# A change to a kernel

A Trainium2 kernel in raw Bass. Each change is traced through the code before it is run; then its result is given, and at the end why.

## The inputs

From the reference program:

~~~python
D_MODEL = 1024
BATCH = 1
SEQ = 1024
DEPTH = 2
DEC_BATCH = 8
DEC_SEQ = 16
PAST_LEN = 1024
CHUNK = 64
N_MIXERS = 2
N_ATT_LAYERS = (DEPTH + 1) // 2
N_MLP_LAYERS = DEPTH // 2
N_HEADS = 8
QK_NOPE_DIM = 128
QK_ROPE_DIM = 64
V_HEAD_DIM = 128
Q_LORA_RANK = 384
KV_LORA_RANK = 256
ROPE_THETA = 10000.0
Q_BLOCK = 128
SGU_CHUNK = 128
SGU_WIDTH = D_MODEL
SGU_GROUPS = 8
SGU_GROUP_DIM = SGU_WIDTH // SGU_GROUPS
D_FF = 4 * D_MODEL
EPS = 1e-6
kernel_name = 'hybrid_mla_chunkmlp_streaming_step'
_drawn_inputs = setup_inputs
def setup_inputs(seed: int = 0) -> dict:
    key = jax.random.key(seed)
    ks = iter(jax.random.split(key, 48))
    def nrm(shape, scale):
        return jax.random.normal(next(ks), shape, jnp.float32) * scale
    def gain(shape):
        return 1.0 + nrm(shape, 0.05)
    NA, NB = N_ATT_LAYERS, N_MLP_LAYERS
    return {
        'x_prompt': nrm((BATCH, SEQ, D_MODEL), 1.0),
        'x_sample': nrm((DEC_BATCH, DEC_SEQ, D_MODEL), 1.0),
        'cache_ckv': nrm((NA, DEC_BATCH, PAST_LEN, KV_LORA_RANK), 1.0),
        'cache_kpe': nrm((NA, DEC_BATCH, PAST_LEN, QK_ROPE_DIM), 1.0),
        'c_prompt': nrm((BATCH, D_MODEL), 1.0),
        'c_sample': nrm((DEC_BATCH, D_MODEL), 1.0),
        'ada_w': nrm((DEPTH, D_MODEL, 6 * D_MODEL), 0.5 * D_MODEL ** -0.5),
        'ada_b': nrm((DEPTH, 6 * D_MODEL), 0.02),
        'norm1_g': gain((DEPTH, D_MODEL)),
        'norm2_g': gain((DEPTH, D_MODEL)),
        'ffn_w1': nrm((DEPTH, D_MODEL, D_FF), D_MODEL ** -0.5),
        'ffn_w2': nrm((DEPTH, D_FF, D_MODEL), D_FF ** -0.5),
        'mla_w_in': nrm((NA, D_MODEL, Q_LORA_RANK + KV_LORA_RANK + QK_ROPE_DIM), D_MODEL ** -0.5),
        'mla_g_qa': gain((NA, Q_LORA_RANK)),
        'mla_g_kva': gain((NA, KV_LORA_RANK)),
        'mla_w_q_up': nrm((NA, Q_LORA_RANK, N_HEADS * (QK_NOPE_DIM + QK_ROPE_DIM)), Q_LORA_RANK ** -0.5),
        'mla_w_uk': nrm((NA, KV_LORA_RANK, N_HEADS, QK_NOPE_DIM), KV_LORA_RANK ** -0.5),
        'mla_w_uv': nrm((NA, KV_LORA_RANK, N_HEADS, V_HEAD_DIM), KV_LORA_RANK ** -0.5),
        'mla_g_qn': gain((NA, QK_NOPE_DIM)),
        'mla_g_qr': gain((NA, QK_ROPE_DIM)),
        'mla_g_kn': gain((NA, QK_NOPE_DIM)),
        'mla_g_kr': gain((NA, QK_ROPE_DIM)),
        'mla_w_o': nrm((NA, N_HEADS * V_HEAD_DIM, D_MODEL), (N_HEADS * V_HEAD_DIM) ** -0.5),
        'cm_w_in': nrm((NB, D_MODEL, 2 * SGU_WIDTH), D_MODEL ** -0.5),
        'cm_g_v': gain((NB, SGU_WIDTH)),
        'cm_w_s': nrm((NB, SGU_GROUPS, SGU_CHUNK, SGU_CHUNK), SGU_CHUNK ** -0.5),
        'cm_b_s': gain((NB, SGU_GROUPS, SGU_CHUNK)),
        'cm_w_o': nrm((NB, SGU_WIDTH, D_MODEL), SGU_WIDTH ** -0.5),
    }
def setup_inputs(seed=0):
    import zlib
    import numpy as np
    out = dict(_drawn_inputs(seed))
    spreads = {}
    factors = {'cache_ckv': 3.66,
     'cache_kpe': 6.95,
     'mla_g_qa': 8.0,
     'mla_g_qn': 8.0,
     'mla_g_qr': 8.0,
     'mla_g_kn': 8.0,
     'cm_b_s': 5.901}
    for name, (base, spread) in spreads.items():
        noise = np.random.default_rng([zlib.crc32(name.encode()), seed]).standard_normal(out[name].shape)
        drawn = base * np.exp(spread * noise) if base else spread * noise
        out[name] = __import__('jax').numpy.asarray(drawn.astype(out[name].dtype))
    for name, factor in factors.items():
        out[name] = (out[name] * factor).astype(out[name].dtype)
    return out
~~~

## The kernel

This version passes the check below. Parts that the changes do not touch are left out, as marked.

~~~python
from contextlib import ExitStack
import numpy as np
import concourse.bass as bass
from concourse import mybir
F32 = mybir.dt.float32
F32R = mybir.dt.float32r
BF16 = mybir.dt.bfloat16
ALU = mybir.AluOpType
ACT = mybir.ActivationFunctionType
AX = mybir.AxisListType
P = 128
D = 1024
# ... lines 13 to 68 left out
def mm3(pe, out, a_hi, a_lo, b_hi, b_lo, first, last, go_on=False):
# ... lines 70 to 476 left out
    PAIRS = H // 2
# ... lines 478 to 489 left out
    before = [sum(len(c) for c in chunks[:n]) for n in range(N + 1)]
# ... lines 491 to 1009 left out
        for half in range(2):
# ... lines 1011 to 1639 left out
GN = NTOK // 4
GK = KT // 2
FFS = FT // 2
SLABS = FT // 4
PAIRS = TT // 2
LAST = SLABS - 1
N_TAB = 3
CHUNKS = (2, 3, 0, 1)
A11, A12, A21, A22 = range(4)
S1, S2, S4 = range(4, 7)
S3 = A21
P1, P2, P3, P4, P5, P6, P7 = range(7)
X, Y = range(2)
HB11, HT1, HT2, HB21, HT3, HT4, HB22 = range(7)
HB12 = HT3
H_FACTORS = {P1: (A11, HB11), P2: (A12, HB21), P3: (S4, HB22), P4: (A22, HT4),
             P5: (S1, HT1), P6: (S2, HT2), P7: (S3, HT3)}
H_ORDER = (P1, P5, P6, P2, P7, P4, P3)
UNITS = 2 * len(H_ORDER)
HI0, LO0 = (HB11, HB21, HB22, HT1, HT3, HT2, HT4), (HB11, HT1, HT3, HT2, HB21, HT4, HB22)
HI1, LO1 = (HB11, HB21, HT1, HT2, HB22, HT3, HT4), (HB11, HT1, HT2, HB21, HT3, HT4, HB22)
SEEN = SEQ - 3 * GN
B11, B12, B21, B22 = range(4)
T1, T2, T4 = range(4, 7)
T3 = B12
# ... lines 1665 to 1679 stand in the diff
def s_place(a, n):
    m = n - STEPS * a.layer
    return m % 3, 32 * (m // 3 + 1) + a.layer * 32 * ((STEPS + 2 - m % 3) // 3)
def token_parts(t):
    parts, n = [], t * P
    while n < (t + 1) * P:
        block = n // GN
        end = min((t + 1) * P, (block + 1) * GN)
        parts.append((block // 2, block % 2, n - block * GN, n - t * P, end - n))
        n = end
    return parts
class Counts:
    def __init__(self, ph):
        sem, sems = ph.sem, ph.sems
        self.w1_in, self.w1_sum, self.w1_hi_ready, self.w1_ready = (
            sems("w1_in", 2), sem("w1_sum"), sem("w1_hi_ready"), sem("w1_ready"))
        self.hid_ready, self.snap, self.c21_ready = sem("hid_ready"), sem("snap"), sem("c21_ready")
        self.hid_read, self.sq_ready = sem("hid_read"), sem("sq_ready")
        self.piece_stored = [sems(f"piece_stored{par}", 2) for par in range(2)]
        self.w2_in, self.w2_sum, self.w2_hi_ready, self.w2_ready = (
            sems("w2_in", 2), sem("w2_sum"), sem("w2_hi_ready"), sem("w2_ready"))
        self.sum_ready, self.sums_stored = sem("sum_ready"), sem("sums_stored")
        self.s_in, self.s_hi_ready, self.s_ready = sems("s_in", 3), sem("s_hi_ready"), sem("s_ready")
        self.s8_in, self.s8_hi_ready, self.s8_ready = sem("s8_in"), sem("s8_hi_ready"), sem("s8_ready")
        self.f_ready, self.taken, self.read, self.added = sem("f_ready"), sem("taken"), sem("read"), sem("added")
        self.gates_in, self.scaled, self.stored = sem("gates_in"), sem("scaled"), sems("stored", PAIRS + 1)
class Half:
    def __init__(self, nc, ph, layer, counts):
# ... lines 1708 to 1745 left out
        self.piece = [[sb(f"piece{par}{i}", kb, [P, 2, 2, GN]) for i, kb in enumerate(kbs)]
                      for par, kbs in enumerate(((192, 196.5), (201, 154)))]
# ... lines 1748 to 1766 left out
        self.tmp = [sb(f"tmp{i}", kb, [P, 512]) for i, kb in enumerate((144, 176, 184, 204))]
# ... lines 1768 to 1785 left out
def s_slot(q, r, slot, e):
    if slot >= 4:
        return r[:, e, slot - 4, :]
    f, side = slot % 2, slot // 2
    return q[:, e, f, side * P:(side + 1) * P]
def s_slots(q, slot):
    f, side = slot % 2, slot // 2
    return q[:, :, f, side * P:(side + 1) * P]
# ... lines 1794 to 1852 left out
class Pair:
    def __init__(self, a, off, m=None):
        self.layer, self.off, self.m, self.par = a.layer, off, m, off % 2
        self.first, self.last = m is None and off == 0, m is None and off == FFS - 1
# ... lines 1857 to 1864 left out
    def piece_free(self):
        return self.times() + 16 * self.par * (self.layer + 1)
# ... lines 1867 to 1869 left out
    return i.count(UNITS, 2 * H_ORDER.index(product) + g + 1)
def hid_reads(i, n):
    return i.count(3, n if i.first else 3 + n, 3)
def c21_takes(i, n):
    return i.count(1, n if i.first else 1 + n, 1)
def mlp_stages(nc, psum, io, ident, c_silu, first):
    layer_io = ((io["x"], io["x_mid"]), (io["x_mid"], io["y"]))
    mixT = io["mixT"].rearrange("k p n -> p k n")
    w1_pairs = [io["w1"][l].rearrange("(i f) p k n -> i p f (k n)", f=2) for l in range(2)]
    w2_pairs = [io["w2"][l].rearrange("(i f) p d -> i p f d", f=2) for l in range(2)]
    hid = io["hid"]
    hid_slabs = hid.rearrange("(s f) p n -> s p f n", f=4)
    hid_sums = io["hid_sums"]
    hid_sum_slabs = hid_sums.rearrange("(s e) p j r n -> s j p e (r n)", e=2)
    hid_8 = io["hid_8"]
    hid_8_slabs = hid_8.rearrange("(s e) p n -> s p e n", e=2)
    def bank(product, g):
        return {P5: 2, P3: 2, P2: 4}.get(product, 6) + g
    def o_bank_of(product, j):
        return {P5: 4, P3: 4, P2: 2}.get(product, 0) + j % 2
    def slabs_of(a):
        return range(SLABS * a.layer, SLABS * (a.layer + 1))
    def steps_of(a):
        return range(STEPS * a.layer, STEPS * (a.layer + 1))
# ... lines 1894 to 1902 stand in the diff
        power_set = ph.sem("power_set")
        @block.sync
        def _(sp):
            def load_m(a, t):
                if t >= 2:
                    sp.wait_ge(a.m_ready, t - 1)
                if a.layer == 1:
                    sp.wait_ge(g.gT_stored, 16 * (t + 1))
                elif t == SAMPLE:
                    sp.wait_ge(a.sample_stored, 16)
                sp.dma_start(a.m[:, t % 2], mixT[:, :, tokens(t)]).then_inc(a.m_in[t % 2], 16)
            def load_x(a, t):
                if t >= 2:
                    sp.wait_ge(a.xn_ready, t - 1)
                    sp.wait_ge(a.x_stored[t % 2], 16 * (t // 2))
                sp.dma_start(a.x[t % 2][:], layer_io[a.layer][0][t]).then_inc(a.x_in[t % 2], 16)
            def store_x(a, t):
                sp.wait_ge(a.x_ready, t + 1)
                sp.dma_start(layer_io[a.layer][1][t], a.x[t % 2][:]).then_inc(a.x_stored[t % 2], 16)
            def load_wo(a, k):
                n = len(a.w_raw)
                if k >= n:
                    sp.wait_ge(a.wo_ready, k - n + 1)
                sp.dma_start(a.w_raw[k % n][:], io[f"w_o{a.layer}"][k]).then_inc(a.wo_in[k % n], 16)
            def load_w1(a, i, ahead):
                par = (i.par + ahead) % 2
                sp.dma_start(a.w_q[par][:].rearrange("p (f s) n -> p f (s n)", f=2), w1_pairs[a.layer][i.index(1, ahead)]
                             ).then_inc(a.c.w1_in[par], 16)
            def store_piece(a, i, f):
# ... lines 1932 to 1935 left out
                sp.dma_start(hid[i.index(2, f)], a.piece[i.par][f][:].rearrange("p a b n -> p (a b n)")
                             ).then_inc(a.c.piece_stored[i.par][f], 16)
# ... lines 1938 to 1950 left out
            def hidden_stored(a, i):
                for par in range(2):
                    for f in range(2):
                        sp.wait_ge(a.c.piece_stored[par][f], pieces_done(a, par, i % SLABS + 1))
                sp.wait_ge(a.c.sums_stored, 64 * 2 * (i + 1) + 1)
            def load_s(a, n):
# ... lines 1957 to 1959 left out
                if n % STEPS >= 3:
# ... lines 1961 to 1973 left out
            def project_steps(a):
# ... lines 1975 to 1993 left out
                for f in range(2):
                    sp.sem_inc(a.c.piece_stored[1][f], 16)
            def hidden_steps(a):
# ... lines 1997 to 2006 left out
                sp.wait_ge(a.c.hid_ready, unit_done(i, P5, 0))
                load_w2(a, slab, 1)
                for n, product in enumerate((P6, P2, P7)):
# ... lines 2010 to 2017 left out
            def output_steps(a):
                for i in slabs_of(a):
# ... lines 2020 to 2033 left out
                    for j in range(PAIRS):
                        n = PAIRS * i + j
                        if n % STEPS + 3 < STEPS:
# ... lines 2037 to 2043 left out
            def load_gate_x(t):
                if t >= 3:
                    sp.wait_ge(g.hT_raw, 2 * (t - 2))
                sp.wait_ge(*tile_stored(first, t))
                sp.dma_start(g.x[t % 3][:], io["x_mid"][t]).then_inc(g.x_in[t % 3], 16)
            def store_gT(t):
                sp.wait_ge(g.gT_ready, 2 * t + 2)
                sp.dma_start(mixT[:, :, tokens(t)], g.gT[:]).then_inc(g.gT_stored, 16)
            def wait_stored(a):
                for t in range(0, TT, 2):
                    sp.wait_ge(*tile_stored(a, t))
            a = first
            sp.sem_inc(a.c.sums_stored, 1)
            project_steps(a)
            hidden_steps(a)
            output_steps(a)
            last = LAST * PAIRS
            sp.wait_ge(a.c.f_ready, pair_end(last + 1))
            load_w(3)
            load_gate_x(0)
            load_gate_x(1)
            sp.wait_ge(a.c.f_ready, pair_end(last + 2))
            load_w(4)
            sp.wait_ge(a.c.f_ready, pair_end(last + 3))
            load_w(5)
# ... lines 2069 to 2075 stand in the diff
            sp.dma_start(g.ws[:, 0], io["w_sT"]).then_inc(g.ws_in, 16)
            sp.dma_start(g.bs[:, 0, :], io["b_sT"]).then_inc(g.const_in, 16)
            for b in range(NB):
                sp.dma_start(g.bs[b * TS:(b + 1) * TS, 1, :], io["b_sT"][0:TS, :]).then_inc(g.const_in, 16)
            sp.dma_start(g.g_v[:], io["cm_g_v"].partition_broadcast(P)).then_inc(g.const_in, 16)
            sp.wait_ge(g.ws_zero, 1)
            for b in range(NB):
                rows = slice(b * TS, (b + 1) * TS)
                sp.dma_start(g.ws[rows, 1, :, rows], io["w_sT"][0:TS, :, 0:TS]).then_inc(g.blocks_in, 16)
            load_w(12)
            load_w(13)
            load_gate_x(2)
            load_w(14)
            load_w(15)
            a = second
            for t in range(2, TT):
                if t + 1 < TT:
                    load_gate_x(t + 1)
                if t == SAMPLE - 1:
                    sp.wait_ge(g.h_ready, SAMPLE)
                    load_table(sp, g.scale_t, io["mod"], 1, SCALE1, SAMPLE, g.stab_in)
                    load_table(sp, g.shift_t, io["mod"], 1, SHIFT1, SAMPLE, g.stab_in)
                    sp.wait_ge(g.hT_raw, 2 * 7)
                    load_m(a, 0)
                    sp.wait_ge(g.hT_raw, 2 * 8)
# ... lines 2101 to 2130 left out
        def _(act):
# ... lines 2132 to 2148 left out
            def take_hT(a, t):
                for half in range(2):
                    act.wait_ge(a.hT_raw, 2 * t + half + 1)
                    turned = psum[:, half, :].rearrange("p (k n) -> p k n", k=GK)
                    for grp, side, to, of, n in token_parts(t):
                        slot = (HB21, HB22)[side] if half else (HB11, HB12)[side]
# ... lines 2155 to 2172 left out
            def w1_hi_q(a, i, ahead, side):
                par = (i.par + ahead) % 2
                if side == 0:
                    act.wait_ge(a.c.w1_in[par], i.times(ahead) + 16)
                else:
                    act.wait_ge(a.c.w1_sum, i.count(4, 4 * ahead + 1))
                part = slice(2 * side, 2 * side + 2)
                act.activation(a.w_qhi[par][:, part, :], a.w_q[par][:, part, :], ACT.Copy).then_inc(a.c.w1_hi_ready, 1)
            def w1_hi_r(a, i, ahead):
                par = (i.par + ahead) % 2
                act.wait_ge(a.c.w1_sum, i.count(4, 4 * ahead + 4))
                act.activation(a.w_rhi[par][:], a.w_r[par][:], ACT.Copy).then_inc(a.c.w1_hi_ready, 1)
            def take_hidden(a, i, product, grp):
                out = {P1: a.snap_p1, P6: a.snap_u2, P7: a.snap_u3}[product]
                act.wait_ge(a.c.hid_ready, unit_done(i, product, grp))
                act.activation(out[:, grp, :], psum[:, bank(product, grp), 0:GN], ACT.Copy).then_inc(a.c.snap, 1)
            def take_c21(a, i, grps):
                act.wait_ge(a.c.hid_ready, unit_done(i, P4, grps[-1]))
                if not i.first:
                    act.wait_ge(a.c.piece_stored[i.par][1], i.piece_free())
                act.activation(a.piece[i.par][1][:, grps[0]:grps[-1] + 1, X, :],
                               psum[:, bank(P4, grps[0]):bank(P4, grps[-1]) + 1, 0:GN], ACT.Copy).then_inc(a.c.c21_ready, 1)
            def hidden_step(a, i):
                for grp in range(2):
                    take_hidden(a, i, P1, grp)
                for grp in range(2):
                    take_hidden(a, i, P6, grp)
# ... lines 2200 to 2204 left out
                for grp in range(2):
                    take_hidden(a, i, P7, grp)
                if i.last:
                    slab, n = SLABS * a.layer, STEPS * a.layer
# ... lines 2209 to 2216 left out
            def first_hidden(a):
                i = Pair(a, 0)
                take_hT(a, SAMPLE - 1)
                take_hidden(a, i, P1, 0)
                squares(a, SAMPLE)
                split_h(a, 1, HB11)
                take_hidden(a, i, P6, 0)
                split_h(a, 1, HB21)
                take_hidden(a, i, P7, 0)
# ... lines 2226 to 2229 left out
                take_hidden(a, i, P1, 1)
# ... lines 2231 to 2233 left out
                take_hidden(a, i, P6, 1)
                w1_hi_q(a, i, 1, 0)
                w1_hi_q(a, i, 1, 1)
                take_hidden(a, i, P7, 1)
# ... lines 2238 to 2240 left out
                u, q = w2_unit(i, e), 2 * i + e
                if half == 0:
                    act.wait_ge(a.c.w2_sum, 4 * q + 2)
                else:
                    act.wait_ge(a.c.w2_in[e], 16 * (i + 1))
                part = slice(2 * half, 2 * half + 2)
                act.activation(a.w_qhi[u][:, part, :], a.w_q[u][:, part, :], ACT.Copy).then_inc(a.c.w2_hi_ready, 1)
            def w2_hi_r(a, i, e):
                u, q = w2_unit(i, e), 2 * i + e
                act.wait_ge(a.c.w2_sum, 4 * q + 4)
                act.activation(a.w_rhi[u][:], a.w_r[u][:], ACT.Copy).then_inc(a.c.w2_hi_ready, 1)
            def w2_hi(a, i, e):
                w2_hi_q(a, i, e, 0)
                w2_hi_q(a, i, e, 1)
                w2_hi_r(a, i, e)
            def s_hi_q(a, n):
                act.wait_ge(a.c.s_in[s_place(a, n)[0]], s_place(a, n)[1])
                r = s_place(a, n)[0]
                act.activation(a.s_qhi[r][:], a.s_q[r][:], ACT.Copy).then_inc(a.c.s_hi_ready, 1)
            def s_hi_r(a, n):
                act.wait_ge(a.c.s_in[s_place(a, n)[0]], s_place(a, n)[1])
                r = s_place(a, n)[0]
                act.activation(a.s_rhi[r][:], a.s_r[r][:], ACT.Copy).then_inc(a.c.s_hi_ready, 1)
            def s8_hi(a, i):
                act.wait_ge(a.c.s8_in, 32 * (i + 1))
# ... lines 2266 to 2298 stand in the diff
                        s8_hi(a, i)
                    if not last and j == 3:
# ... lines 2301 to 2307 stand in the diff
                    if not last and j == 1:
                        w2_hi_r(a, i + 1, 0)
                    if last:
                        extra(j, 2)
            def project_steps(a, start):
                i = Pair(a, 0)
                for slot in range(start, TT):
                    if slot + 1 < TT:
                        split_m(a, slot + 1)
                    if slot >= 1:
                        squares(a, slot - 1)
                    if slot >= 2:
                        take_hT(a, slot - 2)
                    if slot == 6:
                        for part in (HB11, HB21, HB22):
                            split_h(a, 0, part)
                    if slot == 7:
                        split_h(a, 0, HT1)
                        split_h(a, 0, HT3)
                        act.wait_ge(a.m_ready, TT)
                        w1_hi_q(a, i, 0, 0)
                        w1_hi_q(a, i, 0, 1)
                    if slot == 8:
                        split_h(a, 0, HT2)
                        split_h(a, 0, HT4)
# ... lines 2333 to 2340 left out
                act.wait_ge(g.x_in[t % 3], gate_x_loads(t))
                junk = g.early_junk
                if t >= 2:
                    act.wait_ge(g.rstd_ready, t - 1)
                    act.wait_ge(g.vss_ready, max(t - 1, 2))
                    junk = g.junk
                if t >= 1:
                    act.wait_ge(g.ss_ready, t)
                act.activation(junk[:], g.x[t % 3][:], ACT.Square, accum_out=g.ss[:, t % 2:t % 2 + 1]).then_inc(g.ss_ready, 1)
            def split_w(n):
                act.wait_ge(g.raw_in[n % 4], 16 * (n // 4 + 1))
                half, k = n // KT, n % KT
                act.activation(g.w_hi[half][k][:], g.raw[half][k][:], ACT.Copy).then_inc(g.w_hi_ready, 1)
            def gate_hT(t):
                if t == 1:
                    act.wait_ge(*tile_stored(first, 0))
                    act.wait_ge(*tile_stored(first, 2))
                for half in range(2):
                    act.wait_ge(g.hT_raw, 2 * t + half + 1)
                    if t >= 2:
                        act.wait_ge(g.z_raw, z_done(t - 2, 3))
                    act.activation(g.hT_hi[t % 2][:, 4 * half:4 * half + 4, :],
                                   psum[:, turn_bank(t, half), :].rearrange("p (k n) -> p k n", k=4),
                                   ACT.Copy).then_inc(g.hT_hi_ready, 1)
            def gelu(t, n):
# ... lines 2366 to 2372 stand in the diff
                    act.wait_ge(g.mix_raw, t - 1)
                if n == 2 and t >= 2:
                    act.wait_ge(g.gT_raw, 2 * (t - 1))
                act.activation(g.z[:, t % 2, c * 512:(c + 1) * 512], psum[:, z_bank(t, n), :], ACT.Gelu_apprx_tanh
                               ).then_inc(g.z_ready, 1)
            def v_squares(t):
                act.wait_ge(g.z_ready, z_done(t, 1))
                if t >= 2:
                    act.wait_ge(g.vr_ready, t - 1)
                if t >= 1:
                    act.wait_ge(g.vss_ready, t)
                if t >= 2:
                    act.wait_ge(g.ss_ready, min(t + 2, TT))
                act.activation(g.junk[:], g.z[:, t % 2, D:], ACT.Square,
                               accum_out=g.vss[:, t % 2:t % 2 + 1]).then_inc(g.vss_ready, 1)
            def gT_out(t):
                for half in range(2):
                    act.wait_ge(g.gT_raw, 2 * t + half + 1)
                    if t >= 1:
                        act.wait_ge(g.gT_stored, 16 * t)
                    act.activation(g.gT[:, 4 * half:4 * half + 4, :],
                                   psum[:, half, :].rearrange("p (k n) -> p k n", k=4), ACT.Copy
                                   ).then_inc(g.gT_ready, 1)
            def edge(j, place):
                if (j, place) in ((1, 2), (2, 1), (2, 2)):
# ... lines 2398 to 2453 left out
        def _(pool):
# ... lines 2455 to 2460 left out
                pool.tensor_tensor(a.rstd[:, c], a.ms[:, c], a.power, ALU.pow).then_inc(a.rstd_ready, 1)
            def v_rms(t):
                c = slice(t % 2, t % 2 + 1)
                pool.wait_ge(g.vss_ready, t + 1)
                gate_step.run(pool.tensor_scalar(g.vms[:, c], g.vss[:, c], 1.0 / D, EPS, ALU.mult, ALU.add))
                if t >= 2:
                    pool.wait_ge(g.v_ready, t - 1)
                pool.tensor_tensor(g.vr[:, c], g.vms[:, c], g.power, ALU.pow).then_inc(g.vr_ready, 1)
            def w1_sums(a, i, ahead):
                par = (i.par + ahead) % 2
                q, r = a.w_q[par], a.w_r[par]
                s1, s2, s4 = (r[:, s - 4, :] for s in (S1, S2, S4))
                pool.wait_ge(a.c.w1_in[par], i.times(ahead) + 16)
                pool.tensor_tensor(q[:, S3, :], q[:, A21, :], q[:, A11, :], ALU.subtract).then_inc(a.c.w1_sum, 1)
                pool.wait_ge(a.c.w1_sum, i.count(4, 4 * ahead + 1))
                pool.tensor_tensor(s2, q[:, S3, :], q[:, A22, :], ALU.add).then_inc(a.c.w1_sum, 1)
                pool.wait_ge(a.c.w1_sum, i.count(4, 4 * ahead + 2))
                pool.tensor_tensor(s1, s2, q[:, A11, :], ALU.add).then_inc(a.c.w1_sum, 1)
                pool.tensor_tensor(s4, q[:, A12, :], s2, ALU.subtract).then_inc(a.c.w1_sum, 1)
            def h_t3(a, part):
                h, cols = a.h_raw[1], (slice(0, SEEN), slice(SEEN, GN))[part]
                pool.wait_ge(a.hT_out, SAMPLE + part)
                pool.wait_ge(a.t1_ready, (1, 4)[part])
                pool.tensor_tensor(h[HT3][:, :, cols], h[HB12][:, :, cols], h[HB22][:, :, cols], ALU.subtract
# ... lines 2485 to 2496 stand in the diff
                pool.dma_start(layer_io[a.layer][1][t], a.acc[t][:], accum_op=ALU.add).then_inc(tile_stored(a, t)[0], 16)
            def project_steps(a, step, start):
                for t in range(start, TT):
                    rms(a, step, t)
                    if t == 3:
                        w1_sums(a, Pair(a, 0), 0)
                h_t3(a, 0)
                w1_sums(a, Pair(a, 0), 1)
                h_t3(a, 1)
                with pool.Fori(0, FFS // 2 - 1) as m:
                    w1_sums(a, Pair(a, 1, m), 1)
                    w1_sums(a, Pair(a, 2, m), 1)
            def output_steps(a, extra=lambda j, place: None):
                for n in steps_of(a):
# ... lines 2511 to 2521 stand in the diff
                        store_tile(a, 2 * j)
                        store_tile(a, 2 * j + 1)
                store_tile(a, SAMPLE)
            pool.memset(second.power, -0.5).then_inc(power_set, 1)
            pool.memset(g.power, -0.5).then_inc(power_set, 1)
            pool.wait_ge(power_set, 2)
            gate_step = Steps(pool, g.pool_step)
            step = Steps(pool, first.pool_step)
            step.base = 1
            def edge(j, place):
                if j == 3:
                    rms(g, gate_step, place)
            project_steps(first, step, 1)
            output_steps(first, edge)
            pool.wait_ge(*tile_stored(first, 6))
            pool.wait_ge(*tile_stored(first, SAMPLE))
            pool.memset(g.ws[:, 1], 0.0).then_inc(g.ws_zero, 1)
            pool.wait_ge(g.ws_in, 16)
            pool.wait_ge(g.ws_zero, 1)
            pool.memset(g.ws[64:, 0, :, 0:64], 0.0).then_inc(g.ws_ready, 1)
            pool.wait_ge(g.ws_ready, 1)
            v_rms(0)
            v_rms(1)
            rms(g, gate_step, 2)
# ... lines 2546 to 2554 left out
        def _(dve):
# ... lines 2556 to 2616 left out
            def w1_lo_q(a, i, ahead):
                par = (i.par + ahead) % 2
                dve.wait_ge(a.c.w1_sum, i.count(4, 4 * ahead + 4))
                dve.wait_ge(a.c.w1_hi_ready, i.count(3, 3 * ahead + 2))
                dve.tensor_tensor(a.w_qlo[par][:], a.w_q[par][:], f(a.w_qhi[par][:]), ALU.subtract).then_inc(a.c.w1_ready, 1)
            def w1_lo_r(a, i, ahead):
                par = (i.par + ahead) % 2
                dve.wait_ge(a.c.w1_hi_ready, i.count(3, 3 * ahead + 3))
                dve.tensor_tensor(a.w_rlo[par][:], a.w_r[par][:], f(a.w_rhi[par][:]), ALU.subtract).then_inc(a.c.w1_ready, 1)
            def read_hidden(a, i, c, grps):
                product, snap, f_, side = {C11: (P2, a.snap_p1, 0, X), C22: (P5, a.snap_u3, 1, Y),
                                           C12: (P3, a.snap_u2, 0, Y)}[c]
                if c == C11:
                    dve.wait_ge(a.c.snap, i.count(6, 3 * grps[-1] + 1 if i.first else 2))
                if c == C22:
                    dve.wait_ge(a.c.snap, i.count(6, 3 * grps[-1] + 3 if i.first else 6))
                dve.wait_ge(a.c.hid_ready, unit_done(i, product, grps[-1]))
                if not i.first:
                    dve.wait_ge(a.c.piece_stored[i.par][f_], i.piece_free())
                cols = slice(grps[0], grps[-1] + 1)
                b = bank(product, grps[0])
                dve.tensor_tensor(a.piece[i.par][f_][:, cols, side, :], psum[:, b:b + len(grps), 0:GN], snap[:, cols, :],
                                  ALU.add).then_inc(a.c.hid_read, 1)
            def square(a, i, f_):
# ... lines 2641 to 2643 left out
                x = a.piece[i.par][f_][:]
                dve.scalar_tensor_tensor(x, x, 0.0, x, ALU.max, ALU.mult).then_inc(a.c.sq_ready, 1)
            def block_sums(a, i):
                dve.wait_ge(a.c.sq_ready, i.count(2, 2))
                dve.wait_ge(a.c.sums_stored, i.count(64, 1))
                flat = [a.piece[i.par][f_][:].rearrange("p a b n -> p (a b n)") for f_ in range(2)]
                x11, x12, x21, x22 = (flat[f_][:, 0:SEQ].rearrange("p (j s n) -> p j s n", s=2, n=P)[:, :, side, :]
                                      for side in range(2) for f_ in range(2))
# ... lines 2652 to 2663 left out
            def hidden_step(a, i, before):
                both = (0, 1)
                finish_rows(a, before)
                if i.last:
                    slab, n = SLABS * a.layer, STEPS * a.layer
                    w2_sums(a, slab, 0)
                    read_hidden(a, i, C11, both)
                    w2_lo_q(a, slab, 0)
                    read_hidden(a, i, C22, both)
# ... lines 2673 to 2676 left out
                    read_hidden(a, i, C12, both)
# ... lines 2678 to 2680 left out
                read_hidden(a, i, C11, both)
                w1_lo_q(a, i, 1)
                read_hidden(a, i, C22, both)
                w1_lo_r(a, i, 1)
                read_hidden(a, i, C12, both)
            def first_hidden(a):
# ... lines 2687 to 2692 left out
                read_hidden(a, i, C22, (0,))
                h_lo(a, 0, HB22)
                read_hidden(a, i, C11, (0,))
# ... lines 2696 to 2699 left out
                read_hidden(a, i, C12, (0,))
# ... lines 2701 to 2705 left out
                read_hidden(a, i, C22, (1,))
                h_lo(a, 1, HB22)
                read_hidden(a, i, C11, (1,))
                w1_lo_q(a, i, 1)
                w1_lo_r(a, i, 1)
                read_hidden(a, i, C12, (1,))
            def w2_sums(a, i, e):
# ... lines 2713 to 2716 left out
                if i % SLABS == 0 and e == 1:
                    dve.wait_ge(a.c.hid_ready, unit_done(Pair(a, FFS - 1), P6, 1))
                dve.tensor_tensor(t1, w[:, B12, :], w[:, B11, :], ALU.subtract).then_inc(a.c.w2_sum, 1)
                dve.wait_ge(a.c.w2_sum, 4 * q + 1)
                dve.tensor_tensor(w[:, T3, :], w[:, B12, :], w[:, B22, :], ALU.subtract).then_inc(a.c.w2_sum, 1)
                dve.tensor_tensor(t2, w[:, B22, :], t1, ALU.subtract).then_inc(a.c.w2_sum, 1)
                dve.wait_ge(a.c.w2_sum, 4 * q + 3)
                dve.tensor_tensor(t4, w[:, B21, :], t2, ALU.subtract).then_inc(a.c.w2_sum, 1)
            def w2_lo_q(a, i, e):
                u, q = w2_unit(i, e), 2 * i + e
                dve.wait_ge(a.c.w2_sum, 4 * q + 4)
                dve.wait_ge(a.c.w2_hi_ready, 3 * q + 2)
                dve.tensor_tensor(a.w_qlo[u][:], a.w_q[u][:], f(a.w_qhi[u][:]), ALU.subtract).then_inc(a.c.w2_ready, 1)
            def w2_lo_r(a, i, e):
                u, q = w2_unit(i, e), 2 * i + e
                dve.wait_ge(a.c.w2_hi_ready, 3 * q + 3)
                dve.tensor_tensor(a.w_rlo[u][:], a.w_r[u][:], f(a.w_rhi[u][:]), ALU.subtract).then_inc(a.c.w2_ready, 1)
            def s_lo_q(a, n):
                r = s_place(a, n)[0]
                dve.wait_ge(a.c.s_hi_ready, 2 * n + 1)
                dve.tensor_tensor(a.s_qlo[r][:], a.s_q[r][:], f(a.s_qhi[r][:]), ALU.subtract).then_inc(a.c.s_ready, 1)
            def s_lo_r(a, n):
                r = s_place(a, n)[0]
                dve.wait_ge(a.c.s_hi_ready, 2 * n + 2)
                dve.tensor_tensor(a.s_rlo[r][:], a.s_r[r][:], f(a.s_rhi[r][:]), ALU.subtract).then_inc(a.c.s_ready, 1)
            def s8_lo(a, i):
                dve.wait_ge(a.c.s8_hi_ready, i + 1)
# ... lines 2744 to 2768 stand in the diff
            def read_8(a, i):
                for half in range(2):
                    part = a.acc[SAMPLE][:, half * 512:half * 512 + 512]
                    dve.wait_ge(a.c.f_ready, i * N_JOBS + 7 * PAIRS + half + 1)
# ... lines 2773 to 2786 stand in the diff
                dve.tensor_tensor(a.acc[t][:], a.acc[t][:], a.gates[int(t == SAMPLE)][:], ALU.mult).then_inc(a.c.scaled, 1)
            def output_steps(a, extra=lambda j, place: None):
                for n in steps_of(a):
# ... lines 2790 to 2795 stand in the diff
                        w2_sums(a, i + 1, 1)
                    if not last and j == 3:
                        w2_lo_q(a, i + 1, 1)
                    if fresh and j == 0:
                        square(a, Pair(a, FFS - 1), 1)
                        square(a, Pair(a, FFS - 1), 0)
                    read(a, n, C22)
                    if fresh and j == 0:
                        block_sums(a, Pair(a, FFS - 1))
                    if more:
                        s_lo_q(a, n + 1)
                    read(a, n, C11)
                    if more:
                        s_lo_r(a, n + 1)
                    if j == 1:
                        s8_lo(a, i)
                    if fresh and j == 1:
                        w2_sums(a, i + 1, 1)
                    if not last and j == 2:
                        w2_lo_r(a, i + 1, 0)
                    if last:
                        extra(j, 0)
                    read(a, n, C12)
                    if not last and j == 0:
                        w2_sums(a, i + 1, 0)
                    read(a, n, C21)
# ... lines 2822 to 2937 left out
        def _(pe):
# ... lines 2939 to 2961 left out
            def hidden(a, i, product, grp):
                slot, h_slot = H_FACTORS[product]
                u = i.par
                if product == P1:
# ... lines 2966 to 2968 left out
                if product == P5:
# ... lines 2970 to 2972 left out
                if i.first:
                    if grp == 0:
                        if product == P5:
# ... lines 2976 to 2978 left out
                if product == P6:
                    pe.wait_ge(a.c.snap, i.count(6, step + 1))
                if product == P7:
                    pe.wait_ge(a.c.snap, i.count(6, (2 if i.first else 3) + step))
                if product == P4:
                    pe.wait_ge(a.c.snap, i.count(6, (3 if i.first else 5) + step))
                if product == P3:
                    pe.wait_ge(a.c.hid_read, i.count(3, (1, 4)[grp], 3) if i.first else hid_reads(i, 2))
                for k in range(GK):
                    mm = mm3(pe, psum[:, bank(product, grp), 0:GN], a_slot(a.w_qhi[u], a.w_rhi[u], slot, k),
                             a_slot(a.w_qlo[u], a.w_rlo[u], slot, k), a.h_hi[grp][h_slot][:, k, :], a.h_lo[grp][h_slot][:, k, :],
                             k == 0 and product in (P1, P2, P5), k == GK - 1, product not in (P1, P2, P5))
                mm.then_inc(a.c.hid_ready, 1)
            def hidden_step(a, i):
                for product in H_ORDER:
                    for grp in range(2):
                        hidden(a, i, product, grp)
            def output(a, n, product):
                i, j = n // PAIRS, n % PAIRS
                slot, w_slot = FACTORS[product]
                r = s_place(a, n)[0]
                if product == P1:
                    pe.wait_ge(a.c.s_ready, 2 * n + 1)
                    if n % STEPS >= 2:
                        pe.wait_ge(a.c.read, read_done(n - 2, C21))
                if product == P5:
                    pe.wait_ge(a.c.s_ready, 2 * n + 2)
# ... lines 3006 to 3016 stand in the diff
                    u = w2_unit(i, e)
                    if j == 0 and product in (P1, P5):
                        pe.wait_ge(a.c.w2_ready, 4 * i + 2 * e + (1 if product == P1 else 2))
                    mm = mm3(pe, psum[:, o_bank_of(product, j), :], s_slot(a.s_qhi[r], a.s_rhi[r], slot, e),
                             s_slot(a.s_qlo[r], a.s_rlo[r], slot, e), b_slot(a.w_qhi[u], a.w_rhi[u], w_slot),
                             b_slot(a.w_qlo[u], a.w_rlo[u], w_slot), e == 0 and product in (P1, P2, P5), e == 1, product not in (P1, P2, P5))
                mm.then_inc(a.c.f_ready, 1)
            def sample(a, i, half):
                if half == 0:
                    pe.wait_ge(a.c.s8_ready, i + 1)
                    if i % SLABS:
                        pe.wait_ge(a.c.read, i * N_READ)
                    else:
                        pe.wait_ge(a.c.c21_ready, c21_takes(Pair(a, FFS - 1), 1))
                terms = [(slot, w, e) for e in range(2)
                         for slot, w in (((2 * e, B11), (2 * e + 1, B21)), ((4 + e, B22), (2 * e, T3)))[half]]
                for x, (slot, w_slot, e) in enumerate(terms):
                    u = w2_unit(i, e)
                    mm = mm3(pe, psum[:, 6 + half, :], a.s8_hi[:, slot, :], a.s8_lo[:, slot, :],
                             b_slot(a.w_qhi[u], a.w_rhi[u], w_slot), b_slot(a.w_qlo[u], a.w_rlo[u], w_slot),
                             x == 0, x == len(terms) - 1)
                mm.then_inc(a.c.f_ready, 1)
            def output_steps(a, extra=lambda half: None):
                for n in steps_of(a):
# ... lines 3041 to 3048 left out
            def project_steps(a, start):
# ... lines 3050 to 3055 left out
                for grp in range(2):
                    for product_ in H_ORDER:
                        hidden(a, i, product_, grp)
                        if grp == 0 and product_ == P7:
# ... lines 3060 to 3064 left out
            def gate_T(t):
                pe.wait_ge(g.h_ready, t + 1)
                if t == 0:
                    pe.wait_ge(first.c.read, read_done(LAST * PAIRS + 2, C21))
                if t == 1:
                    pe.wait_ge(first.c.read, read_done(LAST * PAIRS + 3, C21))
# ... lines 3071 to 3118 left out
            pe.wait_ge(first.c.read, read_done(LAST * PAIRS + 3, C21))
# ... lines 3120 to 3130 left out
            pe.wait_ge(first.c.read, SLABS * N_READ)
# ... lines 3132 to 3183 left out
    first = Half(nc, ph, 0, Counts(ph))
# ... lines 3185 to 3247 left out
    half = DR // 2
# ... lines 3249 to 3279 left out
~~~

## The check

Each version is built for the chip and then run in the instruction-level simulator with its race detector on. The run must end, and the outputs must be finite and agree with the reference within bounds. A version can fail by a data race, a semaphore race, a deadlock, NaN or inf, wrong values, a read of memory that it has not written, or a refusal by the build. The simulator fills memory that was never written with NaN and refuses most reads of bytes that still belong to an earlier tile.

## Change 1, to the kernel above

~~~diff
--- before.py
+++ after.py
@@ -1665,15 +1665,15 @@
 FACTORS = {P1: (A11, B11), P2: (A12, B21), P3: (S4, B22), P4: (A22, T4), P5: (S1, T1), P6: (S2, T2), P7: (S3, T3)}
 JOBS = (P1, P5, P6, P2, P7, P3, P4)
 N_JOBS = len(JOBS) * PAIRS + 2
-N_READ = 4 * PAIRS + 2
+N_READ = 5 * PAIRS + 2
 STEPS = PAIRS * SLABS
-C22, C11, C12, C21 = range(4)
+C11_FIRST, C22, C11, C12, C21 = range(5)
 def job(n, product):
     return n // PAIRS * N_JOBS + 7 * (n % PAIRS) + JOBS.index(product) + 1
 def pair_end(n):
     return n // PAIRS * N_JOBS + 7 * (n % PAIRS + 1)
 def read_done(n, c):
-    return n // PAIRS * N_READ + 4 * (n % PAIRS) + c + 1
+    return n // PAIRS * N_READ + 5 * (n % PAIRS) + c + 1
 N_SUM = 5
 def pieces_done(a, par, n):
     return 16 * (n + par) + a.layer * 16 * (SLABS + par)
@@ -1894,9 +1894,9 @@
     def snapshot(a, n, m):
         if n % STEPS == 0:
             return a.acc[5][:, 512:]
-        return a.tmp[(3 * n + m) % 4][:]
+        return a.tmp[(2 * n + m) % 4][:]
     def acc_part(a, j, c):
-        side, half = ((1, 1), (0, 0), (0, 1), (1, 0))[c]
+        side, half = ((0, 0), (1, 1), (0, 0), (0, 1), (1, 0))[c]
         return a.acc[2 * j + side][:, half * 512:half * 512 + 512]
     with Phase(nc, "mlp") as ph, nc.Block() as block:
         second, g = Half(nc, ph, 1, first.c), Gate(nc, ph)
@@ -2069,7 +2069,7 @@
             sp.wait_ge(a.c.f_ready, SLABS * N_JOBS)
             for n in range(6, 12):
                 load_w(n)
-            sp.wait_ge(a.c.added, 3 * STEPS)
+            sp.wait_ge(a.c.added, 2 * STEPS)
             load_table(sp, g.scale_t, io["mod"], 1, SCALE1, 0, g.tab_in)
             load_table(sp, g.shift_t, io["mod"], 1, SHIFT1, 0, g.tab_in)
             wait_stored(a)
@@ -2266,33 +2266,32 @@
                 act.activation(a.s8_hi[:], a.s8[:], ACT.Copy).then_inc(a.c.s8_hi_ready, 1)
             def take(a, n, m):
                 i, j = n // PAIRS, n % PAIRS
-                product, c = ((P1, C11), (P6, C12), (P7, C22))[m]
+                product, c = ((P6, C12), (P7, C22))[m]
                 act.wait_ge(a.c.f_ready, job(n, product))
-                if i % SLABS == 0 and m < 2:
-                    if j == 2 and m == 0:
+                if i % SLABS == 0 and m == 0:
+                    if j == 2:
                         act.wait_ge(a.c.piece_stored[1][1], pieces_done(a, 1, SLABS))
-                    if j == 3 and m == 0:
-                        for x, par in ((a.c.piece_stored[0][0], 0), (a.c.piece_stored[0][1], 0), (a.c.piece_stored[1][0], 1)):
+                    if j == 3:
+                        for x, par in ((a.c.piece_stored[0][0], 0), (a.c.piece_stored[0][1], 0)):
                             act.wait_ge(x, pieces_done(a, par, SLABS))
                     out = acc_part(a, j, c)
                 else:
-                    k = 3 * n + m
-                    if i % SLABS:
-                        act.wait_ge(a.c.added, 3 * n - (3, 1, 2)[m])
+                    if i % SLABS or j == 3:
+                        act.wait_ge(a.c.added, 2 * n + m - 3)
                     if n % STEPS == 1:
                         act.wait_ge(a.c.sums_stored, 64 * FFS * (a.layer + 1) + 1)
+                        act.wait_ge(a.c.piece_stored[1][0], pieces_done(a, 1, SLABS))
                     out = snapshot(a, n, m)
                 act.activation(out, psum[:, o_bank_of(product, j), :], ACT.Copy).then_inc(a.c.taken, 1)
             def output_steps(a, extra=lambda j, place: None):
                 for n in steps_of(a):
                     i, j = n // PAIRS, n % PAIRS
                     last, more = i % SLABS == LAST, (n + 1) % STEPS > 0
-                    take(a, n, 0)
                     if more:
                         s_hi_q(a, n + 1)
                     else:
                         extra(j, 0)
-                    take(a, n, 1)
+                    take(a, n, 0)
                     if more:
                         s_hi_r(a, n + 1)
                     if j == 1:
@@ -2301,7 +2300,7 @@
                         w2_hi_r(a, i + 1, 1)
                     if last:
                         extra(j, 1)
-                    take(a, n, 2)
+                    take(a, n, 1)
                     if not last and j in (int(i % SLABS == 0), 2):
                         w2_hi_q(a, i + 1, j // 2, 1)
                         w2_hi_q(a, i + 1, j // 2, 0)
@@ -2366,7 +2365,7 @@
                 act.wait_ge(g.z_raw, z_done(t, n))
                 c = CHUNKS[n]
                 if t == 0 and n == 1:
-                    act.wait_ge(first.c.added, 3 * STEPS)
+                    act.wait_ge(first.c.added, 2 * STEPS)
                 if t == 1 and n == 1:
                     act.wait_ge(*tile_stored(first, 6))
                 if n == 0 and t >= 2:
@@ -2485,12 +2484,12 @@
                                    ).then_inc(a.t1_pool, 1)
             def add(a, n, m):
                 i, j = n // PAIRS, n % PAIRS
-                c = (C11, C12, C22)[m]
+                c = (C12, C22)[m]
                 part = acc_part(a, j, c)
-                pool.wait_ge(a.c.taken, 3 * n + m + 1)
-                if m != 1:
-                    pool.wait_ge(a.c.read, read_done(n, c))
-                pool.tensor_tensor(part, part, snapshot(a, n, m), ALU.add).then_inc(a.c.added, 1 if i % SLABS else 3)
+                pool.wait_ge(a.c.taken, 2 * n + m + 1)
+                if m == 1:
+                    pool.wait_ge(a.c.read, read_done(n, C22))
+                pool.tensor_tensor(part, part, snapshot(a, n, m), ALU.add).then_inc(a.c.added, 1 if i % SLABS else 2)
             def store_tile(a, t):
                 pool.wait_ge(a.x_stored[t % 2], 16 * ((TT + 1 - t % 2) // 2))
                 pool.wait_ge(a.c.scaled, TT * a.layer + t + 1)
@@ -2511,11 +2510,10 @@
                     i, j = n // PAIRS, n % PAIRS
                     last = i % SLABS == LAST
                     if i % SLABS:
-                        add(a, n, 1)
                         add(a, n, 0)
                     if last:
                         extra(j, 0)
-                    add(a, n, 2)
+                    add(a, n, 1)
                     if last:
                         extra(j, 1)
                     if last:
@@ -2744,25 +2742,26 @@
                 dve.tensor_tensor(a.s8_lo[:], a.s8[:], f(a.s8_hi[:]), ALU.subtract).then_inc(a.c.s8_ready, 1)
             def read(a, n, c):
                 i, j = n // PAIRS, n % PAIRS
-                product = {C22: P5, C11: P2, C12: P3, C21: P4}[c]
+                product = {C11_FIRST: P1, C22: P5, C11: P2, C12: P3, C21: P4}[c]
                 part, of = acc_part(a, j, c), psum[:, o_bank_of(product, j), :]
                 fresh = i % SLABS == 0
                 if c == C22 and not fresh:
-                    dve.wait_ge(a.c.added, 3 * n - 9)
+                    dve.wait_ge(a.c.added, 2 * n - 6)
                 if fresh and c == C22 and j == 2:
-                    dve.wait_ge(a.c.added, 3 * n - 3)
+                    dve.wait_ge(a.c.added, 2 * n - 2)
+                if fresh and c == C11_FIRST and j == 2:
                     dve.wait_ge(a.c.piece_stored[1][1], pieces_done(a, 1, SLABS))
-                if fresh and c == C22 and j == 3:
+                if fresh and c == C11_FIRST and j == 3:
                     for x, par in ((a.c.piece_stored[0][0], 0), (a.c.piece_stored[0][1], 0), (a.c.piece_stored[1][0], 1)):
                         dve.wait_ge(x, pieces_done(a, par, SLABS))
-                if c == C11 and fresh:
-                    dve.wait_ge(a.c.taken, 3 * n + 1)
+                if c == C11:
+                    dve.wait_ge(a.c.read, read_done(n, C11_FIRST))
                 if c == C12 and fresh:
-                    dve.wait_ge(a.c.taken, 3 * n + 2)
+                    dve.wait_ge(a.c.taken, 2 * n + 1)
                 if c == C12 and not fresh:
-                    dve.wait_ge(a.c.added, 3 * n + 1)
+                    dve.wait_ge(a.c.added, 2 * n + 1)
                 dve.wait_ge(a.c.f_ready, job(n, product))
-                if fresh and c in (C22, C21):
+                if fresh and c in (C11_FIRST, C22, C21):
                     dve.tensor_copy(part, of).then_inc(a.c.read, 1)
                 else:
                     dve.tensor_tensor(part, part, of, ALU.add).then_inc(a.c.read, 1)
@@ -2773,14 +2772,14 @@
                     if i % SLABS == 0:
                         dve.tensor_copy(part, psum[:, 6 + half, :]).then_inc(a.c.read, 1)
                     else:
-                        dve.wait_ge(a.c.read, (i - 1) * N_READ + 4 * PAIRS + half + 1)
+                        dve.wait_ge(a.c.read, (i - 1) * N_READ + 5 * PAIRS + half + 1)
                         dve.tensor_tensor(part, part, psum[:, 6 + half, :], ALU.add).then_inc(a.c.read, 1)
             def scale(a, t):
                 if t == 0:
                     dve.wait_ge(a.c.gates_in, 16 * (1 + NB) * (a.layer + 1))
                 if t < SAMPLE:
                     n = STEPS * a.layer + LAST * PAIRS + t // 2
-                    dve.wait_ge(a.c.added, 3 * n + 3)
+                    dve.wait_ge(a.c.added, 2 * n + 2)
                     dve.wait_ge(a.c.read, read_done(n, C21))
                 else:
                     dve.wait_ge(a.c.read, SLABS * (a.layer + 1) * N_READ)
@@ -2790,6 +2789,7 @@
                     i, j = n // PAIRS, n % PAIRS
                     last, more = i % SLABS == LAST, (n + 1) % STEPS > 0
                     fresh = i % SLABS == 0
+                    read(a, n, C11_FIRST)
                     if not last and j == (2 if fresh else 1):
                         w2_lo_q(a, i + 1, 0)
                     if not last and not fresh and j == 2:
@@ -3006,11 +3006,11 @@
                 if n % STEPS == 0 and product in (P5, P2):
                     pe.wait_ge(a.c.hid_read, hid_reads(Pair(a, FFS - 1), 1 if product == P5 else 3))
                 if product == P6:
-                    pe.wait_ge(a.c.taken, 3 * n + 1)
+                    pe.wait_ge(a.c.read, read_done(n, C11_FIRST))
                 if product == P7:
-                    pe.wait_ge(a.c.taken, 3 * n + 2)
+                    pe.wait_ge(a.c.taken, 2 * n + 1)
                 if product == P4:
-                    pe.wait_ge(a.c.taken, 3 * n + 3)
+                    pe.wait_ge(a.c.taken, 2 * n + 2)
                 if product == P3:
                     pe.wait_ge(a.c.read, read_done(n, C22))
                 for e in range(2):
~~~

### Trace

1. Hunks in diff order.
   - Constants: `N_READ = 5 * PAIRS + 2`, five read codes, `read_done` with stride 5.
   - `snapshot`: `tmp[(2 * n + m) % 4]`. `acc_part`: a fifth entry, `(0, 0)` for `C11_FIRST`.
   - SP: table load waits `added` at `2 * STEPS`.
   - ACT `take`: the P1 take goes and m is renumbered. Waits on `added` and `piece_stored[1][0]` change. In `output_steps`, `s_hi_q(a, n + 1)` now precedes the first take.
   - ACT `gelu`: `added` constant.
   - Pool `add`: two forms, increments 1, or 2 in a fresh slab.
   - DVE `read`, `read_8`, `scale`: new `C11_FIRST` read of P1's bank, new counts. DVE `output_steps` calls it first in each step.
   - PE `output`: P6 waits `read` instead of `taken`. P7 and P4 use the new `taken` counts.

2. Sizes. `SAMPLE` is 8, since `tile_stored(..., 6)` and `SAMPLE` close the tile list and SEQ is 1024. TT = 9, PAIRS = 4, FT = 32, SLABS = 8, STEPS = 32, and `N_READ` = 22. Reads at n=0 are 1..5, at n=3 are 16..20, then `read_8` gives 21 and 22, and n=4 starts at 23. `read_done(4, C11_FIRST)` = 22+0+0+1 = 23. `read_8` at i=1 waits 0+20+half+1 = 21 or 22, the previous slab's same half. `sample` waits `i * N_READ` = 22. These agree.

3. `taken`: two takes in every step, so the P6 take gives 2n+1 and the P7 take 2n+2. PE P7 waits 2n+1 before accumulating over U2, and P4 waits 2n+2 before accumulating over U3. Pool's `2 * n + m + 1` matches. No skipped take in fresh slabs: both branches reach the activation.

4. `added`: fresh steps run only `add(a, n, 1)`, incrementing by 2. Other steps run both, by 1. After step n the count is 2n+2, and after `add(n, 0)` in a later slab it is 2n+1. Layer 0 ends at 64 = `2 * STEPS`. Layer 1 starts from 64, n=32 ends at 66. `scale` waits 2n+2, at n=31 that is 64. Closed.

5. Snapshot slots. n=0, m=1 uses `acc[5][:, 512:]`. n=1 uses tmp[3], n=2 tmp[1], n=3 tmp[3], n=4 tmp[0] and tmp[1], n=5 tmp[2] and tmp[3]. Is tmp[3] overwritten at n=3 before Pool reads it? The `j == 3` arm waits `2*3+1-3` = 4, which the n=1 add gives. In general slot (n, m) was last used by (n-2, m), whose add brings the count to 2n+m-3, exactly the wait. At n=31, m=1: 60, reached by add(29,1). At n=35 the wait is 68, after n=33. Closed.

6. tmp[3] sits at 204 KiB. `piece[1][0]` sits at 201 KiB and is 2*2*288*4 = 4608 bytes, so it ends at 205.5: they overlap. The old first use of tmp[3] was at n=3, the new one is at n=1. The new line `act.wait_ge(a.c.piece_stored[1][0], pieces_done(a, 1, SLABS))` asks for 16*9 = 144, the initial 16 plus eight stores. DVE's squares for that piece are issued at n=0, ahead of anything this wait holds, so no cycle is visible. tmp[1] moves to n=2, after the `sums_stored` wait at n=1 on ACT. At j=3, the dropped `piece_stored[1][0]` item is already met from n=1.

7. P1's value. The bank is `o_bank_of(P1, j)` = j%2, and P6 continues accumulating in it. DVE reads it under `f_ready` at job P1; PE P6 waits `read_done(n, C11_FIRST)`. PE meanwhile writes P5 in bank 4 or 5. No PE write meets the DVE read in one bank. Fresh slabs copy P1 to the C11 part, later slabs add it; `C11` then adds P2. The sum P1+P2 is still formed once.

8. Same-engine read after write: the Trainium skill's Vector engine page warns that DVE order alone does not make this safe. `C11` waits `read_done(n, C11_FIRST)`. `C11_FIRST` at n=4 reads what `C11` wrote at n=0; PE's P1 at n=4 waited `read_done(2, C21)` and DVE waits that P1. Closed transitively, likewise at n=31 through n=29.

9. Other parts. `C12`: Pool's add(n,0) has no `read` wait, but `taken` implies P6, which implies P1 and so the reads of n-2. DVE then waits 2n+1. `C22`: DVE waits 2n-6, which is add(n-4,1); Pool waits `read_done(n, C22)`. At n=2 the C22 copy overwrites `acc[5][:, 512:]` after `added` >= 2, the n=0 add. Layer 1: n=34 waits 66. Closed.

10. Does moving fresh C11 writes from ACT to DVE expose a piece? At j=2 and j=3 the waits moved onto `C11_FIRST`, ahead of C22 on the same queue. At j=0 it now precedes `square` and `block_sums`. The old ACT write was unordered with these, so an overlap would already have raced. Earlier users of the region feed PE, whose `f_ready` DVE waits.

11. Cycle search at a middle step. DVE reads P1, PE runs P6, ACT takes P6, PE runs P2 and P7, ACT takes P7, DVE's C22 needs only P5, and P3 and P4 follow. `s_lo_q(n+1)` needs `s_hi_q(n+1)`, now earlier on ACT. At n=31 `extra(3, 0)` on ACT runs before the P6 take. DVE reaches its own `extra(3, 0)` through P1, P5, P6 and P2, none needing an ACT take of n=31. Pool's was already behind the P6 take. ACT's edge lines are left out.

12. `s_hi_q(n+1)` lost the P1 take ahead of it. Its slot (n+1)%3 was last read by PE at n-2. ACT's preceding take(n-1, 1) waited `job(n-1, P7)`, past all of n-2. At n=3 this is job(2,P7), which covers n=1. Closed for n >= 2; at n=1, slot 2 follows take(0,1).

13. At n=0, `s_hi_q(1)` formerly followed `job(0, P1)`, after every hidden matmul. Now only `s_in` and ACT's earlier waits precede it; the last printed hidden product is P3, after the P4 that `take_c21` waits for. If `s_qhi[1]` shares bytes with P3's operands, this is a race. The `Half` layout and the last hidden step's lines are left out, so it stays open.

14. Weighing: counts, slots, banks and the tmp[3] overlap all close on printed lines. The riskiest new access is the DVE `C11_FIRST` read of P1's bank, closed by P6's `read_done(n, C11_FIRST)` wait. What remains is the n=0 hoist of `s_hi_q(1)`, a possible race with no printed overlap. The forecast is a pass, with a data race as the alternative.

Verdict before the run: it passes the check (chance of passing: 71 in 100).

### Result

The version passed the check. It also gave the right result on a Trainium2 chip.

## Why change 1 passed

A near version failed with a data race:

~~~text
RaceCondition: Single-core race (core 0)
WRITE(half0_tmp3_8489) without proper synchronization with prior op READ(half0_tmp3_8489) which is Pool instruction #423, but this WRITE is only synchronized with Pool instructions through #422.
Prior Instruction I-13636 :  PL TensorTensor out=[dt.float32@half0_acc3_8480_set+512:[[1024, 128], [1, 512]]] in=[dt.float32@half0_acc3_8480_set+512:[[1024, 128], [1, 512]], dt.float32@half0_tmp3_8489_set:[[512, 128], [1, 512]]] op=AluOpType.add  update:S[mlp_added]+=2
[cut]
~~~

From that version to this one:

~~~diff
--- before.py
+++ after.py
@@ -2277,5 +2277,5 @@
                     out = acc_part(a, j, c)
                 else:
-                    if i % SLABS:
+                    if i % SLABS or j == 3:
                         act.wait_ge(a.c.added, 2 * n + m - 3)
                     if n % STEPS == 1:
~~~

The place that could most easily break is the reuse of `tmp[3]` inside a fresh slab. There only the P7 take (m=1) uses `snapshot`. Slot `(2 * n + m) % 4` is 3 at n=1, 1 at n=2 and 3 again at n=3, while n=0 uses `acc[5][:, 512:]`. ACT must therefore not write `tmp[3]` at n=3 until Pool's add of n=1 has read it. `if i % SLABS or j == 3:` with `act.wait_ge(a.c.added, 2 * n + m - 3)` asks for 4. Fresh adds increment by 2, so 4 means that the adds of n=0 and n=1 are done.

The near version had only `if i % SLABS:`, so the fresh n=3 take had no wait on `added`. Its message prints Pool #423 reading `half0_tmp3_8489` into `half0_acc3_8480` at +512 with `mlp_added` += 2. That is the n=1 add: `acc_part` gives `acc[3]`, upper half, for C22 at j=1. The write is likely ACT's n=3 take; its instruction is not printed. It is ordered only through #422. DVE's j=2 wait for `2 * n - 2` = 2 reaches only the n=0 add, a likely source of that order.

The rule, that a write must be ordered after the previous reader of the slot, comes from the message; the counts come from the code.

The trace in hindsight. The forecast was right. Step 5 decided it: it asked whether `tmp[3]` is overwritten at n=3 before Pool reads it, and closed this with the count 4, on the very line in which the near version differs. Recounted: the add of (n-2, m) brings `added` to 2n+m-3, which is 60 at n=31, m=1 and 68 at n=35, m=1; the piece at 201 KiB takes 4608 bytes and ends at 205.5.

Step 13 rested on the left-out `Half` layout and last hidden lines; the simulator pass shows no race reported there. Step 11 left ACT's edge lines open; the run ended, so no deadlock came from them. Step 14 named the `C11_FIRST` read as the riskiest access, while the near version broke at the snapshot slot.

To carry over. When a change renumbers the users of a rotating scratch buffer, list the slots again for the steps that skip some users, and check that each rewrite waits for the count reached by the previous reader's add, at that step's own increment.
